# A change to a kernel

A Trainium2 kernel in Tile. Each change is traced through the code before it is run; then its result is given, and at the end why.

## The inputs

From the reference program:

~~~python
D_MODEL = 1024
BATCH = 1
SEQ = 512
DEPTH = 2
N_A_LAYERS = DEPTH // 2
N_B_LAYERS = DEPTH - N_A_LAYERS
SSM_EXPAND = 2
SSM_D_INNER = SSM_EXPAND * D_MODEL
SSM_HEAD_DIM = 64
SSM_HEADS = SSM_D_INNER // SSM_HEAD_DIM
SSM_GROUPS = 4
SSM_HEADS_PER_GROUP = SSM_HEADS // SSM_GROUPS
SSM_STATE = 128
SSM_CONV = 4
SSM_CHUNK = 128
SSM_CONV_DIM = SSM_D_INNER + 2 * SSM_GROUPS * SSM_STATE
SSM_IN_DIM = 2 * SSM_D_INNER + 2 * SSM_GROUPS * SSM_STATE + SSM_HEADS
SB_HEADS = 16
SB_HEAD_DIM = 64
SB_WIDTH = SB_HEADS * SB_HEAD_DIM
SB_BLOCK = 128
D_FF = 2816
FFN_CONV = 3
PLE_DIM = 256
NORM_EPS = 1e-6
SSM_NORM_EPS = 1e-5
kernel_name = "yoco_mamba2_stickbreak_hybrid"
~~~

The reference program's inputs, by name, type and shape:

~~~text
x: float32 [1, 512, 1024]
p: float32 [2, 1, 512, 256]
attn_norm: float32 [2, 1024]
ffn_norm: float32 [2, 1024]
ple_norm: float32 [2, 1024]
ssm_in_proj: float32 [1, 1024, 5152]
ssm_conv_w: float32 [1, 4, 3072]
ssm_conv_b: float32 [1, 3072]
ssm_dt_bias: float32 [1, 32]
ssm_a_log: float32 [1, 32]
ssm_d: float32 [1, 32]
ssm_norm: float32 [1, 2048]
ssm_out_proj: float32 [1, 2048, 1024]
kv_norm: float32 [1024]
w_kv: float32 [1024, 2048]
w_q: float32 [1, 1024, 1024]
w_o: float32 [1, 1024, 1024]
ffn_up: float32 [2, 1024, 5632]
ffn_conv_w: float32 [2, 3, 5632]
ffn_conv_b: float32 [2, 5632]
ffn_down: float32 [2, 2816, 1024]
ple_gate: float32 [2, 1024, 1024]
ple_proj: float32 [2, 256, 1024]
final_norm: float32 [1024]
~~~

## The kernel

This version passes the check below.

~~~python
from contextlib import ExitStack, nullcontext
from functools import partial
import numpy as np
import concourse.bass as bass
import concourse.tile as tile
from concourse import mybir
from concourse._compat import with_exitstack
F32 = mybir.dt.float32
F32R = mybir.dt.float32r
AF = mybir.ActivationFunctionType
ALU = mybir.AluOpType
P = 128
T = 512
NCH = 4
KD = 8
NG = 4
NHEAD = 32
PRI = 60
MASKED = -(2.0 ** 100)
def _plan():
    def full(name, kt, ms):
        return [(name, k, m) for m in ms for k in range(kt)]
    o = full("in", 8, list(range(32, 40)) + [16, 17, 18, 19, 20])
    for q in range(11):
        o += full("in", 8, [q, 21 + q])
    o += full("in", 8, range(11, 16))
    o += [("out", k, m) for m in range(3) for k in range(8)]
    o += [("out", k, m) for m in range(3) for k in range(8, 12)] + full("out", 12, [3])
    o += [("out", k, m) for m in range(4) for k in range(12, 16)]
    o += full("out", 16, range(4, 8))
    for i in "01":
        o += full("up" + i, 8, [f for j in range(22) for f in (j, 22 + j)])
        o += full("dn" + i, 22, range(8))
        o += full("pp" + i, 2, range(8))
        o += full("pg" + i, 8, range(8))
        if i == "0":
            o += full("q", 8, [0]) + full("k", 8, [0]) + full("v", 8, [0])
            o += full("q", 8, [1])
            for p in range(8):
                if p < 7:
                    o += full("k", 8, [p + 1]) + full("v", 8, [p + 1])
                if p < 6:
                    o += full("q", 8, [p + 2])
            o += full("o", 6, range(3)) + [("o", 6, m) for m in range(3)] + full("o", 7, [3, 4, 5])
            o += [("o", 7, m) for m in range(6)] + full("o", 8, [6, 7])
    assert len(o) % 8 == 0
    return o
PLAN = _plan()
NUNIT = len(PLAN) // 8
PRM = {}
_o = 0
for _n, _w in (
    ("fn0", 8), ("pn0", 8), ("an1", 8), ("fn1", 8), ("pn1", 8), ("kvn", 8), ("fin", 8),
    ("scw", 96), ("scb", 24), ("fcw0", 132), ("fcb0", 44), ("fcw1", 132), ("fcb1", 44),
    ("snw", 16), ("dsk", 16), ("dtb", 32), ("alog", 32),
):
    PRM[_n] = (_o, _o + _w)
    _o += _w
NPRM = _o
class Weights:
    def __init__(self, nc, pool, src, ahead=2):
        self.nc, self.pool, self.src, self.ahead = nc, pool, src, ahead
        self.units, self.made, self.pos, self.gains = {}, 0, 0, {}
    def make(self, u, between=None):
        nc = self.nc
        raw = self.pool.tile([P, 8, P], F32, tag="raw", name="raw", bufs=3)
        cuts = 2 if u < 1 else 1
        parts = [slice(c * 8 // cuts, (c + 1) * 8 // cuts) for c in range(cuts)]
        for c, part in enumerate(parts):
            nc.sync.dma_start(
                out=raw[:, part].rearrange("p k m -> p (k m)"),
                in_=self.src[u][:, c * KD * P // cuts:(c + 1) * KD * P // cuts],
            )
            if between:
                between()
        name = PLAN[8 * u][0]
        if name in self.gains:
            nc.gpsimd.tensor_tensor(
                out=raw, in0=raw, in1=self.gains[name].unsqueeze(2).to_broadcast([P, 8, P]), op=ALU.mult
            )
        hi = self.pool.tile([P, 8, P], F32R, tag="whi", name="whi", bufs=3)
        lo = self.pool.tile([P, 8, P], F32R, tag="wlo", name="wlo", bufs=3)
        for c, part in enumerate(parts):
            e = nc.gpsimd if name == "in" and (u == 0 and c or 2 < u and (u < 16 or u % 2)) else nc.vector
            nc.scalar.copy(out=hi[:, part], in_=raw[:, part])
            e.tensor_tensor(out=lo[:, part], in0=raw[:, part], in1=hi[:, part].bitcast(F32), op=ALU.subtract)
        self.units[u] = (hi, lo)
    def next(self, what):
        assert PLAN[self.pos] == what, (PLAN[self.pos], what)
        u, i = divmod(self.pos, 8)
        while self.made < min(NUNIT, u + 1 + self.ahead):
            self.make(self.made)
            self.made += 1
        self.pos += 1
        hi, lo = self.units[u]
        return hi[:, i], lo[:, i]
@with_exitstack
def tile_yoco(ctx: ExitStack, tc: tile.TileContext, xT, pT, prm, cst, csb, wdt, wts, out, dbg=None):
    nc = tc.nc
    V, G, A, PE = nc.vector, nc.gpsimd, nc.scalar, nc.tensor
    const = ctx.enter_context(tc.tile_pool(name="const", bufs=1))
    wp = ctx.enter_context(tc.tile_pool(name="wp", bufs=3))
    sb = ctx.enter_context(tc.tile_pool(name="sb", bufs=1))
    dram = ctx.enter_context(tc.tile_pool(name="dram", bufs=1, space=bass.MemoryType.DRAM))
    ps = ctx.enter_context(tc.tile_pool(name="ps", bufs=1, space=bass.MemoryType.PSUM))
    ctx.enter_context(tc.manual_schedule(engines={mybir.EngineType.PE}))
    def H(dt=F32, shape=(P, T), name="h"):
        return sb.tile(list(shape), dt, tag="H", name=name, bufs=44)
    def S(tag, bufs, dt=F32, name=None):
        return sb.tile([P, T], dt, tag=tag, name=name or tag, bufs=bufs)
    def acc_bank(name="acc"):
        return ps.tile([P, T], F32, tag="acc", name=name, bufs=3)
    def aux_bank(name="aux"):
        return ps.tile([P, T], F32, tag="aux", name=name, bufs=5)
    wg = const.tile([P, KD + KD * NHEAD], F32, name="wg")
    nc.sync.dma_start(out=wg, in_=wdt)
    ga, wd = wg[:, 0:KD], wg[:, KD:].rearrange("p (k m) -> p k m", k=KD)
    wdr = const.tile([P, KD, 2 * NHEAD], F32R, name="wdr")
    A.copy(out=wdr[:, :, 0:NHEAD], in_=wd)
    V.tensor_tensor(
        out=wdr[:, :, NHEAD:], in0=wd, in1=wdr[:, :, 0:NHEAD].bitcast(F32), op=ALU.subtract
    )
    xt, xl = [], iter(range(KD))
    def load_x():
        for _ in range(KD // 2):
            x_k = sb.tile([P, T], F32, tag="X", name="x_k", bufs=8)
            nc.sync.dma_start(out=x_k, in_=xT[:, next(xl)])
            xt.append(x_k)
    wt = Weights(nc, wp, wts)
    wt.make(0, load_x)
    wt.made = 1
    pm = const.tile([P, NPRM], F32, name="pm")
    ct = const.tile([P, 416], F32, name="ct")
    ident, tri, ones, id2 = ct[:, 0:128], ct[:, 128:256], ct[:, 256:384], ct[:, 384:416]
    onesr = const.tile([P, P], F32R, name="onesr")
    mhalf = const.tile([P, 4], F32, name="mhalf")
    G.memset(mhalf, -0.5)
    def par(n):
        return pm[:, PRM[n][0]:PRM[n][1]]
    hi_act = [None]
    def split(src, gain=None, hi_eng="a", lo_eng="v", hi=None, lo=None):
        hi = hi or H(F32R, name="hi")
        lo = lo or H(F32R, name="lo")
        if gain is None:
            (A.copy if hi_eng == "a" else V.tensor_copy)(out=hi, in_=src)
            (V if lo_eng == "v" else G).tensor_tensor(out=lo, in0=src, in1=hi.bitcast(F32), op=ALU.subtract)
        else:
            if hi_eng == "a":
                hi_act[0] = A.activation(out=hi, in_=src, func=AF.Identity, scale=gain)
            else:
                V.tensor_scalar(out=hi, in0=src, scalar1=gain, scalar2=None, op0=ALU.mult)
            V.scalar_tensor_tensor(
                out=lo, in0=src, scalar=gain, in1=hi.bitcast(F32), op0=ALU.mult, op1=ALU.subtract
            )
        return hi, lo
    def product(acc, name, m, ks, rhs, start=True, stop=True, hooks=None):
        ks = list(ks)
        for n, k in enumerate(ks):
            if hooks and n in hooks:
                hooks[n]()
            wh, wl = wt.next((name, k, m))
            xh, xl = rhs[k]
            PE.matmul(acc, lhsT=wl, rhs=xh, start=start and n == 0, stop=False)
            PE.matmul(acc, lhsT=wh, rhs=xl, start=False, stop=False)
            PE.matmul(acc, lhsT=wh, rhs=xh, start=False, stop=stop and n == len(ks) - 1)
    class Norm:
        def __init__(self, n, eps, kt, late=False):
            self.n, self.eps, self.kt, self.k, self.r = n, eps, kt, 0, None
            self.late, self.acc = late, S("acc_sq", 1)
        def add(self, src, cuts=1):
            last = self.k == self.kt - 1
            t = self.acc if self.k == 0 else S("sq", 2)
            for c in range(cuts):
                cs = slice(c * T // cuts, (c + 1) * T // cuts)
                A.activation(out=t[:, cs], in_=src[:, cs], func=AF.Square)
            self.sq = t
            if self.k and not (last and self.late):
                G.tensor_tensor(out=self.acc, in0=self.acc, in1=t, op=ALU.add)
            self.k += 1
        def sums(self):
            pt = aux_bank("nsum")
            for n, a in enumerate([self.acc, self.sq] if self.late else [self.acc]):
                for c in range(NCH):
                    PE.matmul(
                        pt[:, c:c + 1], lhsT=a[:, c * P:(c + 1) * P], rhs=ones[:, 0:1],
                        start=n == 0 and c == 0, stop=n == int(self.late) and c == NCH - 1, skip_group_check=True,
                    )
            with tc.high_priority(offset=100):
                self.scales(pt)
        def scales(self, pt):
            ms = const.tile([P, NCH], F32, tag="ms", name="ms", bufs=2)
            V.tensor_scalar(
                out=ms, in0=pt[:, 0:NCH], scalar1=1.0 / self.n, scalar2=self.eps, op0=ALU.mult, op1=ALU.add
            )
            G.tensor_tensor(out=ms, in0=ms, in1=mhalf, op=ALU.pow)
            cut = [slice(c * P, (c + 1) * P) for c in range(NCH)]
            if self.late:
                self.dg = [S("dg", 2)]
                for c, cs in enumerate(cut):
                    if c % 2:
                        A.activation(out=self.dg[0][:, cs], in_=ident, func=AF.Identity, scale=ms[:, c:c + 1])
                    else:
                        V.tensor_scalar(
                            out=self.dg[0][:, cs], in0=ident, scalar1=ms[:, c:c + 1], scalar2=None, op0=ALU.mult
                        )
                return
            hi, lo = self.dg = S("dg", 2, F32R), S("dg", 2, F32R)
            for c, cs in enumerate(cut):
                V.tensor_scalar(out=hi[:, cs], in0=ident, scalar1=ms[:, c:c + 1], scalar2=None, op0=ALU.mult)
                V.scalar_tensor_tensor(
                    out=lo[:, cs], in0=ident, scalar=ms[:, c:c + 1], in1=hi[:, cs].bitcast(F32),
                    op0=ALU.mult, op1=ALU.subtract,
                )
        def spread(self):
            self.pr = aux_bank("nspr")
            for n, a in enumerate(self.dg):
                PE.matmul(
                    self.pr, lhsT=ones if self.late else onesr, rhs=a, start=n == 0, stop=n == len(self.dg) - 1
                )
            self.r = S("r", 2)
            A.copy(out=self.r, in_=self.pr)
    def residual(k, acc, norm, gain):
        V.tensor_tensor(out=xt[k], in0=acc, in1=xt[k], op=ALU.add)
        r = split(xt[k], gain)
        norm.add(xt[k])
        return r
    LO = [slice(0, 64), slice(64, 128)]
    n0 = Norm(1024, 1e-6, KD)
    xg = []
    for k in range(KD):
        xg.append(split(xt[k], ga[:, k:k + 1], hi_eng="va"[k % 2]))
    last_hi = hi_act[0]
    dt_ps = aux_bank()
    b0 = acc_bank()
    for k in range(KD):
        for i in range(2):
            PE.matmul(
                dt_ps[0:64], lhsT=wdr[:, k], rhs=xg[k][i], start=k == 0 and i == 0, stop=k == KD - 1 and i == 1,
            )
        product(b0, "in", 32, [k], xg, start=k == 0, stop=k == KD - 1)
    for k in range(KD):
        with tc.issue_after(last_hi.ins) if k > 2 else nullcontext():
            n0.add(xt[k])
    nc.sync.dma_start(out=ct, in_=cst)
    nc.sync.dma_start(out=pm, in_=prm)
    A.copy(out=onesr, in_=ones)
    for a in (par("scw"), par("scb")):
        V.tensor_scalar(out=a, in0=a, scalar1=0.5, scalar2=None, op0=ALU.mult)
    for i in "01":
        cw = par("fcw" + i).rearrange("p (j two k) -> p j two k", two=2, k=3)[:, :, 0]
        cb = par("fcb" + i).rearrange("p (j two) -> p j two", two=2)[:, :, 0]
        V.tensor_scalar(out=cw, in0=cw, scalar1=0.5, scalar2=None, op0=ALU.mult)
        V.tensor_scalar(out=cb, in0=cb, scalar1=0.5, scalar2=None, op0=ALU.mult)
    def conv(acc, r, w, b, taps, f):
        t = S("t", 2)
        V.tensor_tensor(out=t, in0=acc, in1=r, op=ALU.mult)
        c = S("c", 3)
        A.activation(
            out=c, in_=t, func=AF.Identity, scale=w[:, f * taps + taps - 1:f * taps + taps], bias=b[:, f:f + 1]
        )
        for s in range(1, taps):
            i = f * taps + taps - 1 - s
            V.scalar_tensor_tensor(
                out=c[:, s:], in0=t[:, :T - s], scalar=w[:, i:i + 1], in1=c[:, s:], op0=ALU.mult, op1=ALU.add
            )
        return c
    def xbc_ps(f, hooks=None):
        acc = acc_bank()
        product(acc, "in", 16 + f, range(KD), xg, hooks=hooks)
        return acc
    def xbc(f, acc=None):
        acc = acc or xbc_ps(f)
        with tc.high_priority(offset=PRI):
            return silu_conv(f, acc)
    def silu_conv(f, acc):
        c = conv(acc, n0.r, par("scw"), par("scb"), 4, f)
        th = S("th", 1)
        A.activation(out=th, in_=c, func=AF.Tanh)
        o = H(name="xbc") if f < 16 else sb.tile([P, T], F32, tag="X", name="bc", bufs=8)
        V.scalar_tensor_tensor(out=o, in0=th, scalar=1.0, in1=c, op0=ALU.add, op1=ALU.mult)
        return o
    b1 = xbc_ps(17)
    b2 = xbc_ps(18, hooks={0: n0.sums, 6: n0.spread})
    dtr = S("e", 2, name="dtr")
    with tc.high_priority(offset=200):
        V.tensor_tensor(out=dtr[0:64], in0=dt_ps[0:64], in1=n0.r[0:64], op=ALU.mult)
    bT = [xbc(16, b0), xbc(17, b1), xbc(18, b2)]
    tok = H(shape=(P, 4, P), name="tok")
    dt, acs, dst, esum = (tok[:, i] for i in range(4))
    tmp = S("d", 6, name="tmp").rearrange("p (i m) -> p i m", m=P)
    xd, u, sx, q_ = (tmp[:, i] for i in range(4))
    tm2 = S("d", 6, name="tm2").rearrange("p (i m) -> p i m", m=P)
    s2, mx, ea, adt = (tm2[:, i] for i in range(4))
    def dt_part1():
        pt = aux_bank()
        for c in range(NCH):
            PE.matmul(
                pt[:, c * 32:(c + 1) * 32], lhsT=dtr[0:64, c * P:(c + 1) * P], rhs=id2[0:64], start=True, stop=True
            )
        with tc.high_priority(offset=400):
            dt_chain(pt)
    def dt_chain(pt):
        V.tensor_tensor(
            out=xd.rearrange("p (c h) -> p c h", c=NCH), in0=pt[:, 0:P].rearrange("p (c h) -> p c h", c=NCH),
            in1=par("dtb").unsqueeze(1).to_broadcast([P, NCH, NHEAD]), op=ALU.add,
        )
        V.tensor_scalar(out=mx, in0=xd, scalar1=0.0, scalar2=None, op0=ALU.max)
        V.scalar_tensor_tensor(out=u, in0=mx, scalar=-2.0, in1=xd, op0=ALU.mult, op1=ALU.add)
        A.activation(out=u, in_=u, func=AF.Exp)
        V.tensor_scalar(out=sx, in0=u, scalar1=2.0, scalar2=None, op0=ALU.add)
        V.reciprocal(out=sx, in_=sx)
        V.tensor_tensor(out=sx, in0=sx, in1=u, op=ALU.mult)
        V.tensor_tensor(out=s2, in0=sx, in1=sx, op=ALU.mult)
        V.tensor_scalar(out=q_, in0=s2, scalar1=1.0 / 15, scalar2=None, op0=ALU.mult)
        for k in (13, 11, 9, 7, 5, 3):
            V.scalar_tensor_tensor(out=q_, in0=q_, scalar=1.0 / k, in1=s2, op0=ALU.add, op1=ALU.mult)
        V.scalar_tensor_tensor(out=q_, in0=q_, scalar=1.0, in1=sx, op0=ALU.add, op1=ALU.mult)
        V.scalar_tensor_tensor(out=dt, in0=q_, scalar=2.0, in1=mx, op0=ALU.mult, op1=ALU.add)
        A.activation(out=ea[:, 0:NHEAD], in_=par("alog"), func=AF.Exp)
        V.scalar_tensor_tensor(
            out=adt.rearrange("p (c h) -> p c h", c=NCH), in0=dt.rearrange("p (c h) -> p c h", c=NCH), scalar=-1.0,
            in1=ea[:, 0:NHEAD].unsqueeze(1).to_broadcast([P, NCH, NHEAD]), op0=ALU.mult, op1=ALU.mult,
        )
    def dt_part2():
        pa = aux_bank()
        PE.matmul(pa[:, 0:P], lhsT=tri, rhs=adt, start=True, stop=True)
        PE.matmul(pa[:, P:2 * P], lhsT=ones, rhs=adt, start=True, stop=True)
        V.tensor_copy(out=acs, in_=pa[:, 0:P])
        V.tensor_tensor(out=dst, in0=pa[:, P:2 * P], in1=acs, op=ALU.subtract)
        A.activation(out=dst, in_=dst, func=AF.Exp)
        A.activation(out=esum, in_=pa[:, P:2 * P], func=AF.Exp)
    rows = dram.tile([NHEAD, T], F32, name="rows")
    def dt_part3():
        pr = aux_bank()
        for c in range(NCH):
            PE.transpose(out=pr[0:NHEAD, c * P:(c + 1) * P], in_=acs[:, c * 32:(c + 1) * 32], identity=ident)
        rs = S("t", 2, name="rs")
        V.tensor_copy(out=rs[0:NHEAD], in_=pr[0:NHEAD])
        nc.sync.dma_start(out=rows, in_=rs[0:NHEAD])
    bT.append(xbc(19, xbc_ps(19, hooks={3: dt_part1})))
    cT = [xbc(20), xbc(21), xbc(22, xbc_ps(22, hooks={6: dt_part2})), xbc(23, xbc_ps(23, hooks={4: dt_part3}))]
    def heads(a, g):
        return lambda c: a[:, c * 32 + g * 8:c * 32 + g * 8 + 8].unsqueeze(2).to_broadcast([P, 8, 64])
    def v8(a):
        return a.rearrange("p (h d) -> p h d", h=8)
    xs = {}
    GRP, ROWS, PAIR = {}, {}, {}
    def grp_a(g):
        pcb = aux_bank("pcb")
        for c in range(NCH):
            cs = slice(c * P, (c + 1) * P)
            PE.matmul(pcb[:, cs], lhsT=bT[g][:, cs], rhs=cT[g][:, cs], start=True, stop=True)
        cb = H(name="cb")
        V.tensor_tensor(
            out=cb.rearrange("p (c l) -> p c l", c=NCH), in0=pcb.rearrange("p (c l) -> p c l", c=NCH),
            in1=tri.unsqueeze(1).to_broadcast([P, NCH, P]), op=ALU.mult,
        )
        pb = aux_bank("pb")
        for c in range(NCH - 1):
            PE.transpose(out=pb[:, c * P:(c + 1) * P], in_=bT[g][:, c * P:(c + 1) * P], identity=ident)
        btok = H(name="btok")
        A.copy(out=btok[:, 0:3 * P], in_=pb[:, 0:3 * P])
        GRP[g] = dict(cb=cb, btok=btok, xr=[], xrd=[], prev=[None])
    def grp_x(g, c):
        px = aux_bank("px")
        for j in range(4):
            PE.transpose(out=px[:, j * P:(j + 1) * P], in_=xs[4 * g + j][:, c * P:(c + 1) * P], identity=ident)
        x_c = H(name="xr")
        with tc.high_priority(offset=150):
            V.tensor_tensor(out=v8(x_c), in0=v8(px), in1=heads(dt, g)(c), op=ALU.mult)
            GRP[g]["xr"].append(x_c)
            if c < NCH - 1:
                xd_c = H(name="xrd")
                G.tensor_tensor(out=v8(xd_c), in0=v8(x_c), in1=heads(dst, g)(c), op=ALU.mult)
                GRP[g]["xrd"].append(xd_c)
    def grp_s(g, c):
        G_ = GRP[g]
        pst = aux_bank("pst")
        PE.matmul(pst, lhsT=G_["btok"][:, c * P:(c + 1) * P], rhs=G_["xrd"][c], start=True, stop=True)
        st = H(name="st")
        if c == 0:
            A.copy(out=st, in_=pst)
        else:
            G.tensor_tensor(out=v8(st), in0=v8(G_["prev"][c]), in1=heads(esum, g)(c), op=ALU.mult)
            V.tensor_tensor(out=st, in0=pst, in1=st, op=ALU.add)
        G_["prev"].append(st)
    def load_rows(q):
        ROWS[q] = []
        for h in (2 * q, 2 * q + 1):
            d = S("d", 6)
            nc.sync.dma_start(out=d, in_=rows[h:h + 1].to_broadcast([P, T]))
            ROWS[q].append(d)
    def pair_a(q):
        g, j = divmod(q, 4)
        cb = GRP[g]["cb"]
        mts = []
        e = S("e", 2)
        for i in range(2):
            h = 2 * q + i
            d = ROWS[q][i]
            A.activation(out=e[LO[i], P:], in_=d[LO[i], P:], func=AF.Exp)
            for c in range(NCH):
                cs = slice(c * P, (c + 1) * P)
                A.activation(
                    out=d[:, cs], in_=d[:, cs], func=AF.Relu, scale=-1.0, bias=acs[:, c * 32 + h:c * 32 + h + 1]
                )
            A.activation(out=d, in_=d, func=AF.Exp, scale=-1.0)
            (G if i else V).tensor_tensor(out=d, in0=d, in1=cb, op=ALU.mult)
            mts.append(d)
        PAIR[q] = (mts, e)
    def pair_b(q, sz):
        g, j = divmod(q, 4)
        mts, e = PAIR.pop(q)
        xr, prev = GRP[g]["xr"], GRP[g]["prev"]
        py = aux_bank("py")
        for c in range(NCH):
            for i in range(2):
                PE.matmul(
                    py[i * 64:(i + 1) * 64, c * P:(c + 1) * P], lhsT=xr[c][:, (2 * j + i) * 64:(2 * j + i + 1) * 64],
                    rhs=mts[i][:, c * P:(c + 1) * P], start=True, stop=True,
                )
        po = aux_bank("po")
        for c in range(1, NCH):
            cs = slice(c * P, (c + 1) * P)
            PE.matmul(po[:, cs], lhsT=prev[c][:, j * P:(j + 1) * P], rhs=cT[g][:, cs], start=True, stop=True)
        V.tensor_tensor(out=e[:, P:], in0=po[:, P:], in1=e[:, P:], op=ALU.mult)
        y = H(name="y")
        V.scalar_tensor_tensor(
            out=y, in0=xs[q], scalar=par("dsk")[:, q:q + 1], in1=py, op0=ALU.mult, op1=ALU.add
        )
        G.tensor_tensor(out=y[:, P:], in0=y[:, P:], in1=e[:, P:], op=ALU.add)
        V.scalar_tensor_tensor(out=y, in0=sz, scalar=0.5, in1=y, op0=ALU.mult, op1=ALU.mult)
        return y
    def z_tile(q, hooks=None):
        acc = acc_bank()
        product(acc, "in", q, range(KD), xg, hooks=hooks)
        t = S("t", 2)
        V.tensor_tensor(out=t, in0=acc, in1=n0.r, op=ALU.mult)
        th = S("th", 1)
        A.activation(out=th, in_=t, func=AF.Tanh, scale=0.5)
        o = H(name="sz")
        V.scalar_tensor_tensor(out=o, in0=th, scalar=1.0, in1=t, op0=ALU.add, op1=ALU.mult)
        return o
    gn = [None] * 16
    gts, gnorm = {}, {}
    def grp_norm(g):
        for j in range(4):
            f = 4 * g + j
            V.scalar_tensor_tensor(
                out=gts[f], in0=gts[f], scalar=par("snw")[:, f:f + 1], in1=gnorm[g].r, op0=ALU.mult, op1=ALU.mult
            )
            if dbg:
                dbg("g", f, gts[f])
            gn[f] = split(gts[f], hi=S("ot", 8, F32R) if f < 8 else None)
    for j in range(4):
        xs[j] = xbc(j)
        if j == 1:
            load_rows(0)
            load_rows(1)
        if j == 2:
            grp_a(0)
    pair_a(0)
    xs[4] = xbc(4)
    for c in range(NCH):
        grp_x(0, c)
    szs = {}
    accs = []
    nrm = Norm(1024, 1e-6, KD)
    for q in range(16):
        g, j = divmod(q, 4)
        if j == 0:
            gnorm[g] = Norm(512, 1e-5, 4)
        if 0 < q < 15:
            load_rows(q + 1)
        hk = {7: gnorm[g - 1].spread} if j == 1 and g else None
        if q < 11:
            szs[q] = z_tile(q, hooks=hk)
        elif q < 13:
            szs[2 * q - 11] = z_tile(2 * q - 11)
        elif q == 13:
            szs[15] = z_tile(15, hooks=hk)
        else:
            accs.append(acc_bank())
            product(accs[-1], "out", q - 13, range(8), gn, stop=False)
        if hk:
            grp_norm(g - 1)
        if j == 0 and g:
            grp_s(g, 0)
        if q < 15:
            pair_a(q + 1)
        if j == 0:
            grp_s(g, 1 if g else 0)
        if j == 1 and g < 3:
            grp_a(g + 1)
        hx = {3: partial(grp_s, g, 2)} if j == 0 else None
        if q == 0:
            hx = {2: partial(grp_s, 0, 1), 5: partial(grp_s, 0, 2)}
        if j == 3 and g < 3:
            hx = {n: partial(grp_x, g + 1, c) for c, n in enumerate((2, 4, 6, 7))}
        if q < 11:
            xs[q + 5] = xbc(q + 5, xbc_ps(q + 5, hooks=hx))
        elif q < 13:
            szs[2 * q - 10] = z_tile(2 * q - 10, hooks=hx)
        if j == 0 and g:
            gnorm[g - 1].sums()
        gts[q] = pair_b(q, szs.pop(q))
        gnorm[g].add(gts[q])
        if q == 13:
            accs.append(acc_bank())
            product(accs[-1], "out", 0, range(8), gn, stop=False)
    for k in range(KD):
        xt[k] = sb.tile([P, T], F32, tag="X", name="x_k", bufs=8)
        nc.sync.dma_start(out=xt[k], in_=xT[:, k])
    product(accs[0], "out", 0, range(8, 12), gn, start=False, stop=False)
    product(accs[1], "out", 1, range(8, 12), gn, start=False, stop=False)
    product(accs[2], "out", 2, range(8, 12), gn, start=False, stop=False, hooks={0: gnorm[3].sums})
    accs.append(aux_bank("acc3"))
    product(accs[3], "out", 3, range(12), gn, stop=False, hooks={2: gnorm[3].spread})
    grp_norm(3)
    xg = []
    def res_out(m, acc):
        xg.append(residual(m, acc, nrm, par("fn0")[:, m:m + 1]))
        if dbg:
            dbg("x1", m, xt[m])
    for m in range(4):
        product(accs[m], "out", m, range(12, 16), gn, start=False)
        res_out(m, accs[m])
    for m in range(4, KD):
        acc = acc_bank()
        product(acc, "out", m, range(16), gn)
        res_out(m, acc)
    def layer_tail(i, xg, nrm, nrm_next, next_split):
        h, cs, wait = [], [], []
        def glu(acc, f):
            cs.append(conv(acc, nrm.r, par(f"fcw{i}"), par(f"fcb{i}"), 3, f))
            if f % 2:
                c0, c1 = cs[-2:]
                th = S("th", 1)
                A.activation(out=th, in_=c0, func=AF.Tanh)
                V.scalar_tensor_tensor(out=th, in0=th, scalar=1.0, in1=c0, op0=ALU.add, op1=ALU.mult)
                hf = S("d", 6, name="hf")
                G.tensor_tensor(out=hf, in0=th, in1=c1, op=ALU.mult)
                h.append(split(hf))
        for f in range(44):
            acc = acc_bank()
            m = f // 2 + 22 * (f % 2)
            product(acc, f"up{i}", m, range(KD), xg, hooks={0: {7: nrm.sums}, 1: {6: nrm.spread}}.get(f))
            wait.append((acc, f))
            if f >= 1:
                for a_ in wait:
                    glu(*a_)
                wait = []
        nrm = Norm(1024, 1e-6, KD)
        pk = []
        for k in range(2):
            p_k = S("e", 2, name="p_k") if k else S("t", 2, name="p_k")
            nc.sync.dma_start(out=p_k, in_=pT[i][:, k])
            hi, lo = S("d", 6, F32R, name="ph"), S("d", 6, F32R, name="pl")
            A.copy(out=hi, in_=p_k)
            V.tensor_tensor(out=lo, in0=p_k, in1=hi.bitcast(F32), op=ALU.subtract)
            pk.append((hi, lo))
        xg = []
        for m in range(KD):
            acc = acc_bank()
            product(acc, f"dn{i}", m, range(22), h)
            xg.append(residual(m, acc, nrm, par(f"pn{i}")[:, m:m + 1]))
            if dbg:
                dbg(f"xf{i}", m, xt[m])
        pp = []
        for m in range(KD):
            acc = acc_bank()
            product(acc, f"pp{i}", m, range(2), pk)
            pp_m = H(name="pp")
            A.copy(out=pp_m, in_=acc)
            pp.append(pp_m)
        nrm.sums()
        res = []
        for m in range(KD):
            acc = acc_bank()
            product(acc, f"pg{i}", m, range(KD), xg, hooks={4: nrm.spread} if m == 0 else None)
            t = S("t", 2)
            cuts = 1 if next_split or m < KD - 1 else 2
            for c in range(cuts):
                cs = slice(c * T // cuts, (c + 1) * T // cuts)
                V.tensor_tensor(out=t[:, cs], in0=acc[:, cs], in1=nrm.r[:, cs], op=ALU.mult)
                A.activation(out=t[:, cs], in_=t[:, cs], func=AF.Tanh, scale=0.5)
            for c in range(cuts):
                cs = slice(c * T // cuts, (c + 1) * T // cuts)
                V.scalar_tensor_tensor(
                    out=t[:, cs], in0=t[:, cs], scalar=1.0, in1=pp[m][:, cs], op0=ALU.add, op1=ALU.mult
                )
                V.scalar_tensor_tensor(
                    out=xt[m][:, cs], in0=t[:, cs], scalar=0.5, in1=xt[m][:, cs], op0=ALU.mult, op1=ALU.add
                )
            if next_split:
                res.append(split(xt[m]))
            nrm_next.add(xt[m], cuts)
            if not next_split:
                res.append(H(name="xo"))
                A.activation(out=res[m], in_=xt[m], func=AF.Identity, scale=par("fin")[:, m:m + 1])
            if dbg:
                dbg(f"xp{i}", m, xt[m])
        return res
    n_kv = Norm(1024, 1e-6, KD)
    wt.gains = {"q": par("an1"), "k": par("kvn"), "v": par("kvn")}
    xg = layer_tail(0, xg, nrm, n_kv, True)
    cbt = S("d", 6, name="cbt")
    nc.sync.dma_start(out=cbt, in_=csb)
    cr = H(F32R, name="cr")
    A.copy(out=cr, in_=cbt)
    ntri, nones, mask = cr[:, 0:128], cr[:, 128:256], cr[:, 256:512]
    identr = const.tile([P, P], F32R, name="identr")
    A.copy(out=identr, in_=ident)
    qs, ks, vs = {}, {}, {}
    def proj(name, m, hooks=None):
        acc = acc_bank()
        product(acc, name, m, range(KD), xg, hooks=hooks)
        return acc
    def q_split(p, acc):
        t = S("t", 2)
        V.scalar_tensor_tensor(out=t, in0=acc, scalar=0.125, in1=n_kv.r, op0=ALU.mult, op1=ALU.mult)
        qs[p] = []
        for i in range(2):
            me, ot = LO[i], LO[1 - i]
            qh, ql = H(F32R, name="qh"), H(F32R, name="ql")
            V.tensor_copy(out=qh[me], in_=t[me])
            V.tensor_copy(out=qh[ot], in_=t[me])
            V.tensor_tensor(out=ql[me], in0=t[me], in1=qh[me].bitcast(F32), op=ALU.subtract)
            V.tensor_copy(out=ql[ot], in_=ql[me].bitcast(F32))
            qs[p].append((qh, ql))
    def k_split(p, acc):
        t = S("t", 2)
        V.tensor_tensor(out=t, in0=acc, in1=n_kv.r, op=ALU.mult)
        ks[p] = []
        for i in range(2):
            me, ot = LO[i], LO[1 - i]
            kk = H(F32R, name="kk")
            V.tensor_copy(out=kk[me], in_=t[me])
            V.tensor_tensor(out=kk[ot], in0=t[me], in1=kk[me].bitcast(F32), op=ALU.subtract)
            ks[p].append(kk)
    def v_evac(p, acc):
        t = S("t", 2, name="v")
        V.tensor_tensor(out=t, in0=acc, in1=n_kv.r, op=ALU.mult)
        vs[p] = t
    def v_split(p):
        t = vs[p]
        pv = acc_bank("pv")
        for c in range(NCH):
            PE.transpose(out=pv[:, c * P:(c + 1) * P], in_=t[:, c * P:(c + 1) * P], identity=ident)
        pv4 = pv.rearrange("p (c i d) -> p c i d", c=NCH, i=2)
        vs[p] = []
        for i in range(2):
            vv = H(F32R, shape=(P, NCH, 2, 64), name="vv")
            A.copy(out=vv[:, :, 0], in_=pv4[:, :, i])
            V.tensor_tensor(out=vv[:, :, 1], in0=pv4[:, :, i], in1=vv[:, :, 0].bitcast(F32), op=ALU.subtract)
            vs[p].append(vv)
    PARTS = [[(0, 2, 0), (1, 2, 256)], [(0, 3, 0), (0, 1, 128)], [(1, 3, 0), (1, 1, 128)], [(0, 0, 0)], [(1, 0, 0)]]
    def scores(p, parts):
        z = aux_bank("z")
        for n, (i, b, c0) in enumerate(parts):
            w = T - b * P
            for m in range(2):
                PE.matmul(
                    z[:, c0:c0 + w], lhsT=ks[p][i][:, b * P:(b + 1) * P], rhs=qs[p][i][m][:, b * P:],
                    start=n == 0 and m == 0, stop=False, skip_group_check=True,
                )
        cols = [c0 for _, _, c0 in parts]
        if len(cols) == 1:
            PE.matmul(z[:, 0:P], lhsT=identr, rhs=mask[:, 0:P], start=False, stop=True, skip_group_check=True)
        else:
            zz = z.rearrange("p (a b) -> p a b", b=cols[1])[:, 0:2, 0:P]
            PE.matmul(
                zz, lhsT=identr, rhs=mask.rearrange("p (a b) -> p a b", b=P),
                start=False, stop=True, skip_group_check=True,
            )
        return z
    def att_a(p):
        zs, es, sp = [], [], []
        for n, parts in enumerate(PARTS):
            z = scores(p, parts)
            e = S("d", 6, name="e") if n < 3 else S("c", 3, name="e")
            A.activation(out=e, in_=z, func=AF.Abs)
            last = A.activation(out=e, in_=e, func=AF.Exp, scale=-1.0)
            zs.append(z)
            es.append(e)
        with tc.issue_after(last.ins):
            for z, e in zip(zs, es):
                ln = A.activation(out=e, in_=e, func=AF.Ln, bias=1.0)
        for z, e in zip(zs, es):
            V.scalar_tensor_tensor(out=e, in0=z, scalar=0.0, in1=e, op0=ALU.max, op1=ALU.add)
            hi, lo = H(F32R, name="sh"), H(F32R, name="sl")
            V.tensor_copy(out=hi, in_=e)
            G.tensor_tensor(out=lo, in0=e, in1=hi.bitcast(F32), op=ALU.subtract)
            sp.append((hi, lo))
        return zs, sp, ln
    def att_b(p, zs, sp, ln):
        s2, sa, sc = sp[0], sp[1], sp[2]
        more = {
            1: [(384, 512, sa, 0), (256, 512, s2, 0)],
            0: [(128, 256, sa, 0), (384, 512, sc, 0)],
            2: [(384, 512, sc, 0), (256, 512, s2, 256)],
            3: [(128, 512, sa, 128), (256, 512, s2, 0), (384, 512, sa, 0)],
            4: [(128, 512, sc, 128), (256, 512, s2, 256), (384, 512, sc, 0)],
        }
        ws = {}
        for n in (1, 0, 2, 3, 4):
            z = zs[n]
            mm = [(z, ntri, s_) for s_ in sp[n]]
            for c0, c1, t_, f0 in more[n]:
                mm += [(z[:, c0:c1], nones, s_[:, f0:f0 + c1 - c0]) for s_ in t_]
            for k, (o_, l_, r_) in enumerate(mm):
                PE.matmul(o_, lhsT=l_, rhs=r_, start=False, stop=k == len(mm) - 1, skip_group_check=True)
            w = S("c", 3, name="w")
            with tc.issue_after(ln.ins):
                A.activation(out=w, in_=z, func=AF.Exp)
            hi, lo = H(F32R, name="wh"), H(F32R, name="wl")
            V.tensor_copy(out=hi, in_=w)
            (V if n > 2 else G).tensor_tensor(out=lo, in0=w, in1=hi.bitcast(F32), op=ALU.subtract)
            ws[n] = (hi, lo)
        return ws
    o_t = []
    def att_c(p, ws, bank=acc_bank):
        ot = S("e", 2)
        for i in range(2):
            po = bank("pav")
            mm = []
            for b, t_, f0 in ((0, ws[3 + i], 0), (1, ws[1 + i], 128), (2, ws[0], i * 256), (3, ws[1 + i], 0)):
                mm += [(po[:, b * P:], vs[p][i][:, b], s_[:, f0:f0 + T - b * P]) for s_ in t_]
            for n, (o_, l_, r_) in enumerate(mm):
                PE.matmul(
                    o_, lhsT=l_.rearrange("p a d -> p (a d)"), rhs=r_, start=n == 0, stop=n == len(mm) - 1,
                )
            tp = S("th", 1, name="tp")
            with tc.high_priority(offset=300):
                A.copy(out=tp[0:64], in_=po[64:128])
                V.tensor_tensor(out=ot[LO[i]], in0=po[0:64], in1=tp[0:64], op=ALU.add)
        if dbg:
            dbg("o", p, ot)
        o_t.append(split(ot, hi_eng="v", lo_eng="g" if p < 7 else "v", lo=S("ot", 8, F32R)))
    qa = proj("q", 0)
    ka = proj("k", 0, hooks={2: n_kv.sums})
    va = proj("v", 0, hooks={1: n_kv.spread})
    q_split(0, qa)
    k_split(0, ka)
    v_evac(0, va)
    qa = proj("q", 1)
    v_split(0)
    q_split(1, qa)
    ws = None
    for p in range(8):
        zz = att_a(p)
        if p:
            att_c(p - 1, ws)
        if p < 7:
            kp = proj("k", p + 1)
            with tc.high_priority(offset=200):
                k_split(p + 1, kp)
            vp = proj("v", p + 1)
            with tc.high_priority(offset=200):
                v_evac(p + 1, vp)
        if p == 7:
            for m in (1, 2):
                accs.append(acc_bank())
                product(accs[m], "o", m, range(6), o_t, stop=False)
        ws = att_b(p, *zz)
        if p < 7:
            v_split(p + 1)
        if p < 6:
            q_split(p + 2, proj("q", p + 2))
        if p == 6:
            accs = [acc_bank()]
            product(accs[0], "o", 0, range(6), o_t, stop=False)
    for m in range(3):
        product(accs[m], "o", m, [6], o_t, start=False, stop=False)
    for m in (3, 4):
        accs.append(aux_bank("acc_o"))
        product(accs[m], "o", m, range(7), o_t, stop=False)
    att_c(7, ws, aux_bank)
    accs.append(aux_bank("acc_o"))
    product(accs[5], "o", 5, range(7), o_t, stop=False)
    nrm = Norm(1024, 1e-6, KD)
    xg = []
    for m in range(KD):
        if m < 6:
            acc = accs[m]
            product(acc, "o", m, [7], o_t, start=False)
        else:
            acc = acc_bank()
            product(acc, "o", m, range(KD), o_t)
        xg.append(residual(m, acc, nrm, par("fn1")[:, m:m + 1]))
        if dbg:
            dbg("x4", m, xt[m])
    n_f = Norm(1024, 1e-6, KD, late=True)
    xo = layer_tail(1, xg, nrm, n_f, False)
    n_f.sums()
    n_f.spread()
    for k in range(KD):
        g = k in (1, 4, 6)
        (G if g else V).tensor_tensor(out=xo[k], in0=xo[k], in1=n_f.r if g else n_f.pr, op=ALU.mult)
        nc.sync.dma_start(out=out[:, k], in_=xo[k])
def _feat(v):
    return np.ascontiguousarray(v.reshape(-1, P, *v.shape[1:]).swapaxes(0, 1)).reshape(P, -1)
def _layout(i):
    a = {k: np.asarray(v) for k, v in i.items()}
    d = {}
    d["xT"] = np.ascontiguousarray(a["x"][0].T.reshape(KD, P, T).transpose(1, 0, 2))
    d["pT"] = np.ascontiguousarray(a["p"][:, 0].transpose(0, 2, 1).reshape(2, 2, P, T).transpose(0, 2, 1, 3))
    up_order = [o for j in range(22) for o in (j, 22 + j)]
    cols = []
    for l in range(2):
        cols += [_feat(a["attn_norm"][l])] if l else []
        cols += [_feat(a["ffn_norm"][l]), _feat(a["ple_norm"][l])]
    cols += [_feat(a["kv_norm"]), _feat(a["final_norm"])]
    cols += [_feat(a["ssm_conv_w"][0].T), _feat(a["ssm_conv_b"][0])]
    for l in range(2):
        cw = a["ffn_conv_w"][l].T.reshape(44, P, 3)[up_order].reshape(-1, 3)
        cb = a["ffn_conv_b"][l].reshape(44, P)[up_order].reshape(-1)
        cols += [_feat(cw), _feat(cb)]
    cols += [_feat(a["ssm_norm"][0]), _feat(np.repeat(a["ssm_d"][0], 64))]
    cols += [np.broadcast_to(a["ssm_dt_bias"][0], (P, 32)), np.broadcast_to(a["ssm_a_log"][0], (P, 32))]
    d["prm"] = np.ascontiguousarray(np.concatenate(cols, axis=1))
    r = np.arange(P)
    ident = np.eye(P, dtype=np.float32)
    tri = (r[:, None] <= r[None, :]).astype(np.float32)
    id2 = ((r[:, None] % 32 == np.arange(32)[None, :]) & (r[:, None] < 64)).astype(np.float32)
    d["cst"] = np.concatenate([ident, tri, np.ones((P, P), np.float32), id2], axis=1)
    ntri = -(r[:, None] >= r[None, :]).astype(np.float32)
    mask = np.where(r[:, None] >= r[None, :], np.float32(MASKED), np.float32(0.0)).astype(np.float32)
    d["csb"] = np.concatenate([ntri, -np.ones((P, P), np.float32), mask, mask], axis=1)
    w = a["ssm_in_proj"][0]
    d["wdt"] = np.concatenate([_feat(a["attn_norm"][0]), _feat(w[:, 5120:])], axis=1)
    mats = {
        "in": w[:, :5120],
        "out": a["ssm_out_proj"][0], "q": a["w_q"][0], "k": a["w_kv"][:, :1024], "v": a["w_kv"][:, 1024:],
        "o": a["w_o"][0],
    }
    for l in range(2):
        mats[f"up{l}"], mats[f"dn{l}"] = a["ffn_up"][l], a["ffn_down"][l]
        mats[f"pg{l}"], mats[f"pp{l}"] = a["ple_gate"][l], a["ple_proj"][l]
    wts = np.empty((NUNIT, P, 8, P), np.float32)
    for n, (name, k, m) in enumerate(PLAN):
        wts[n // 8, :, n % 8] = mats[name][k * P:(k + 1) * P, m * P:(m + 1) * P]
    d["wts"] = wts.reshape(NUNIT, P, 8 * P)
    return d
_ORDER = ["xT", "pT", "prm", "cst", "csb", "wdt", "wts"]
def kernel(**inputs):
    import concourse.bacc as _bacc
    import concourse.tile as _tile
    from concourse.bass_utils import run_bass_kernel_spmd as _run
    lay = _layout(inputs)
    nc = _bacc.Bacc("TRN2", target_bir_lowering=False, num_devices=1)
    arrays, args = {}, []
    for name in _ORDER:
        arrays[f"in_{name}"] = lay[name]
        args.append(nc.dram_tensor(f"in_{name}", lay[name].shape, F32, kind="ExternalInput").ap())
    args.append(nc.dram_tensor("out_0", (P, KD, T), F32, kind="ExternalOutput").ap())
    with _tile.TileContext(nc) as tc:
        tile_yoco(tc, *args)
    r = _run(nc, [arrays], core_ids=[0])
    got = np.asarray(r.results[0]["out_0"])
    return np.ascontiguousarray(got.transpose(2, 1, 0).reshape(1, T, KD * P))
~~~

## The check

Each version is built for the chip and then run in the instruction-level simulator with its race detector on. The run must end, and the outputs must be finite and agree with the reference within bounds. A version can fail by a data race, a semaphore race, a deadlock, NaN or inf, wrong values, a read of memory that it has not written, or a refusal by the build. The simulator fills memory that was never written with NaN and refuses most reads of bytes that still belong to an earlier tile. Tile gives a tile its slot at its first write; tiles of one tag take their slots in the order in which the code first writes them, while other ready work may be reordered; a deadlock over slots is found when the kernel is built.

## Change 1, to the kernel above

~~~diff
--- before.py
+++ after.py
@@ -15,7 +15,7 @@
 KD = 8
 NG = 4
 NHEAD = 32
-PRI = 60
+PRI = 20
 MASKED = -(2.0 ** 100)
 def _plan():
     def full(name, kt, ms):
@@ -105,7 +105,7 @@
     ps = ctx.enter_context(tc.tile_pool(name="ps", bufs=1, space=bass.MemoryType.PSUM))
     ctx.enter_context(tc.manual_schedule(engines={mybir.EngineType.PE}))
     def H(dt=F32, shape=(P, T), name="h"):
-        return sb.tile(list(shape), dt, tag="H", name=name, bufs=44)
+        return sb.tile(list(shape), dt, tag="H", name=name, bufs=43)
     def S(tag, bufs, dt=F32, name=None):
         return sb.tile([P, T], dt, tag=tag, name=name or tag, bufs=bufs)
     def acc_bank(name="acc"):
@@ -281,7 +281,7 @@
         return o
     b1 = xbc_ps(17)
     b2 = xbc_ps(18, hooks={0: n0.sums, 6: n0.spread})
-    dtr = S("e", 2, name="dtr")
+    dtr = S("e", 3, name="dtr")
     with tc.high_priority(offset=200):
         V.tensor_tensor(out=dtr[0:64], in0=dt_ps[0:64], in1=n0.r[0:64], op=ALU.mult)
     bT = [xbc(16, b0), xbc(17, b1), xbc(18, b2)]
@@ -394,7 +394,7 @@
         g, j = divmod(q, 4)
         cb = GRP[g]["cb"]
         mts = []
-        e = S("e", 2)
+        e = S("e", 3)
         for i in range(2):
             h = 2 * q + i
             d = ROWS[q][i]
@@ -553,7 +553,7 @@
         nrm = Norm(1024, 1e-6, KD)
         pk = []
         for k in range(2):
-            p_k = S("e", 2, name="p_k") if k else S("t", 2, name="p_k")
+            p_k = S("e", 3, name="p_k") if k else S("t", 2, name="p_k")
             nc.sync.dma_start(out=p_k, in_=pT[i][:, k])
             hi, lo = S("d", 6, F32R, name="ph"), S("d", 6, F32R, name="pl")
             A.copy(out=hi, in_=p_k)
@@ -720,7 +720,7 @@
         return ws
     o_t = []
     def att_c(p, ws, bank=acc_bank):
-        ot = S("e", 2)
+        ot = S("e", 3)
         for i in range(2):
             po = bank("pav")
             mm = []
~~~

### Trace

1. The hunks in order.
 - `PRI = 60` becomes 20; it is used only in `xbc`'s `tc.high_priority(offset=PRI)`.
 - Tag H goes from 44 to 43 slots of 2 KiB per partition.
 - Tag e goes from 2 to 3 slots, at `dtr`, `pair_a`, `p_k` and `att_c`. No shape, index or PSUM tag changes.

2. Space: H gives up 512*4 = 2048 B per partition and e takes 2048 B. The SBUF sum is unchanged, and every `S("e", ...)` site now says 3.

3. Does PRI matter for correctness? It reorders ready work only, and first writes inside one tag keep code order. TensorE is under `manual_schedule`, so its order is the code's. Nothing fails from it by itself.

4. Question: is 43 enough for H in the SSM phase? Tiles live before the q loop:
 - xg hi and lo, 16
 - tok, 1
 - xs0..4, 5
 - cb0 and btok0, 2
 - xr, 4, and xrd, 3

 The total is 31.

5. First trip, q=0: sz0 makes 32 and the three st tiles make 35. btok0 and three xrd go, leaving 31. xs5 and y0 make 33, and sz0 and xs0 free, giving 31.

6. q=3: 34 at entry and sz3 makes 35. `grp_x(1, c)` adds 7, giving 42, and xs8 makes 43, which fits. y3 is the 44th, but the `py` and `po` matmuls of `pair_b(3)` need no H tile. They finish the reads of xr0 and st0, so 7 slots come back before y3 is written.

7. q=7: 38 at entry and sz7 makes 39. xr, xrd, xr, xrd reach 43, and the third xr waits. Aux banks then hold px2 and px3, and py7 and po7 make four of five. TensorE gets through `pair_b(7)`, which releases xr1 and st1. This closes through the spare aux banks.

8. q=9: `grp_norm(1)` leaves eight lo tiles in H, since hi uses "ot" for f < 8. Before y9 the live set is xg 16, tok 1, xs9..14 6, cb2, cb3, btok3, xr 4, st 3, lo 8, y8, sz9, which is 43. y9 has to wait. cb2's last reader is `pair_a(11)` at q=10, which uses only d tiles (rows 9, 10 and 11 take 6 slots) and e(11). e(9), e(10) and e(11) fit in the new three slots, so `pair_a(11)` can run ahead and cb2 frees. The wider e tag closes this place.

9. q=10: after y9, sz9 and xs9 free. Then sz10 and xs15 (`xs[q + 5]`) are written. The live set is:
 - xg 16, still needed by z_tile 11..15
 - tok 1
 - xs10..15, 6
 - cb3 and btok3, 2
 - xr of group 2, 4
 - st of group 2, 3
 - lo of gn 0..7, 8
 - y8 and y9, 2
 - sz10, 1

 The sum is 43. `y = H(name="y")` in `pair_b(10)` is the 44th. The old count of 44 met it exactly.

10. Can anything free a slot without y10? cb2 is already spent. cb3 lasts to `pair_a(15)`. btok3 waits for `grp_s(3, 2)`, whose xrd comes later in H order. The lo tiles wait for the "out" products at q=13 and later. xs10 and sz10 are read by y10's own chain. Only the matmuls of `pair_b(11)` could end xr and st of group 2.

11. Does TensorE reach them? py10 stays held, because its reader is the op that writes y10. po10 is freed by the multiply into e. At q=11 z_tile(11) runs; its t is written, but sz11 queues behind y10. z_tile(12) carries `grp_x(3, c)` at hooks 2, 4, 6 and 7. Each px is read only by its `x_c`, an H tile behind y10, so px0..px3 all stay held. With py10 that is five of `bufs=5`. Next in TensorE order is py11, a sixth aux bank.

12. The cycle: y10 waits for an H slot, the slot waits for `pair_b(11)`'s matmuls, py11 waits for an aux bank, and the banks wait for y10 and the xr tiles behind it. The third e slot breaks no edge here. With 44 slots y10 fits, sz10 and xs10 free, sz11 and xr(3,0) fit, and px1..3 plus py11 and po11 make exactly five.

13. Later places (tail, attention) come after this point and cannot be met first. No race or unwritten read comes from the diff, as Tile places the waits.

14. Ranking: the slot cycle at y10 is independent of timing, since tag order and TensorE order are both fixed. The forecast is a deadlock over slots found at build.

Verdict before the run: it deadlocks (chance of passing: 9 in 100).

### Result

The version deadlocked.

~~~text
DeadlockException: Deadlock detected!
Tile x_k_2976 (needed by I-2977, InstDMACopy from kernel.py::513) is waiting for a slot of tag 'X' of pool 'sb' (bufs=8); all of that tag's slots are held by bc_545, bc_595, x_k_2964, x_k_2966, x_k_2968, x_k_2970, x_k_2972, x_k_2974.
Tile e_2609 (needed by I-2610, InstActivation from kernel.py::401) is waiting for a slot of tag 'e' (without tag= or offset=, a tile's tag is its name) of pool 'sb' (bufs=3); all of that tag's slots are held by e_2205, e_2337, e_2456.
Tile d_2708 (needed by I-2709, InstDMACopy from kernel.py::391) is waiting for a slot of tag 'd' (without tag= or offset=, a tile's tag is its name) of pool 'sb' (bufs=6); all of that tag's slots are held by d_2296, d_2298, d_2415, d_2417, d_2564, d_2566.
Tile y_2408 (needed by I-2409, InstTensorScalarPtr from kernel.py::428) is waiting for a slot of tag 'H' of pool 'sb' (bufs=43); all of that tag's slots are held by btok_2231, cb_2225, hi_107, hi_111, hi_115, hi_119, hi_123, hi_127, hi_131, hi_135, lo_108, lo_112, lo_116, lo_120, lo_124, lo_128, lo_132, lo_136, lo_1608, lo_1613, lo_1618, lo_1623, lo_2187, lo_2192, lo_2197, lo_2202, st_2033, st_2052, st_2073, sz_2335, tok_344, xbc_1694, xbc_1813, xbc_1966, xbc_2100, xbc_2273, xbc_2392, xr_1910, xr_1925, xr_1940, xr_1952, y_2134, y_2289.
Tile py_2542 (needed by I-2543, InstMatmult from kernel.py::418) is waiting for a slot of tag 'aux' of pool 'ps' (bufs=5); all of that tag's slots are held by px_2484, px_2499, px_2514, px_2526, py_2394.
Tile th_2538 (needed by I-2539, InstActivation from kernel.py::440) is waiting for a slot of tag 'th' (without tag= or offset=, a tile's tag is its name) of pool 'sb' (bufs=1); all of that tag's slots are held by th_2452.
Tile whi_2632 (needed by I-2634, InstTensorCopy from kernel.py::85) is waiting for a slot of tag 'whi' (without tag= or offset=, a tile's tag is its name) of pool 'wp' (bufs=3); all of that tag's slots are held by whi_2422, whi_2474, whi_2571.
[cut]
~~~

## Trying a fix

Steps 9 to 12 hold: y_2408 is y10, blocked with tag H full at bufs=43; py_2542 is py11, blocked by four px tiles and py_2394. The same missing slot also breaks `layer_tail`: 22 h pairs need 44 H tiles until the last "dn" product.

~~~diff
--- before.py
+++ after.py
@@ -425,5 +425,5 @@
             PE.matmul(po[:, cs], lhsT=prev[c][:, j * P:(j + 1) * P], rhs=cT[g][:, cs], start=True, stop=True)
         V.tensor_tensor(out=e[:, P:], in0=po[:, P:], in1=e[:, P:], op=ALU.mult)
-        y = H(name="y")
+        y = S("X", 8, name="y") if 7 < q < 12 else H(name="y")
         V.scalar_tensor_tensor(
             out=y, in0=xs[q], scalar=par("dsk")[:, q:q + 1], in1=py, op0=ALU.mult, op1=ALU.add
@@ -541,5 +541,5 @@
                 hf = S("d", 6, name="hf")
                 G.tensor_tensor(out=hf, in0=th, in1=c1, op=ALU.mult)
-                h.append(split(hf))
+                h.append(split(hf, lo=S("ot", 8, F32R) if len(h) < 8 else None))
         for f in range(44):
             acc = acc_bank()
~~~

y8 to y11 use X slots left by spent bT and cT tiles; at most seven X slots are held, and `grp_norm(2)` frees these y tiles before cT[3] ends. Eight h lo tiles use idle ot slots, leaving 36 in H. No space is added. Attention recounts to waits that TensorE can resolve within 43. The risk is a miscount there or an unexpected wait of the x_k loads, which now follow y in tag X. Chance of passing: 88 in 100.

The patched version passed the check.

The run confirms that the two patched lines cure the fault with `bufs=43`, `PRI = 20` and three e slots kept; no chip ran it. Neither line was run alone, so the `layer_tail` fault rests on its count. "at most seven X slots are held" covers bT, cT and y tiles alone: the x_k tiles take the rest. Given up is some room for early x_k loads, since y8 to y11 hold X slots until `grp_norm(2)`.

## Why change 1 failed

The deciding rule is in the message: a tile waits while all slots of its tag are held. First writes of one tag keep code order, so a tile behind the waiting one cannot step past it.

With 44 slots, y10 took the last slot and its chain then released others. The same count also held `layer_tail` exactly: each "dn" product reads all 22 (hi, lo) pairs, so none can leave before the last product has read it.

On a chip. The build stops while the instructions are being ordered, so no program exists and nothing reaches a chip.

The trace in hindsight. The forecast was right, and steps 9 to 12 decided it. The result bears out step 8: `y_2289` is held, so y9 did get its slot, with three e slots present. It also bears out step 11 on the banks. Step 3 fits the patched version, which passes with `PRI = 20`. Step 13 is right that later places could not be met first, but it leaves the tail uncounted. That was harmless for the verdict and not for a repair: by count, the 44 tiles of h cannot fit in 43 slots, which the stop at y10 hid.

To carry over. When a tag loses a slot, count its live tiles at each peak of the unrolled code, in first-write order, and count past the first peak that fails before choosing a repair. At a peak that exceeds the count, follow whether the in-order TensorE stream can reach the releasing matmuls before its PSUM banks are all held by readers queued behind the waiting tile.
